# Keeping the PE busy with filler matmuls, one modulation unit moved into the first mixer stage, and a fused final norm with its stores issued from SP

A Trainium2 kernel in raw Bass, reviewed for correctness before it was run.

## The reference

~~~python
import math
import jax, jax.numpy as jnp
from jax import lax
import numpy as np
D_MODEL = 1024
BATCH = 1
SEQ = 128
DEPTH = 4
DEC_BATCH = 1
DEC_SEQ = 256
PAST_LEN = 128
GRID_W = 64
N_MIXERS = 3
N_A = (DEPTH + 2) // 3
N_B = (DEPTH + 1) // 3
N_C = DEPTH // 3
N_MOD = 9
D_FF = ((8 * D_MODEL // 3 + 127) // 128) * 128
EPS = 1e-6
H_A = D_MODEL // 128
DK_A = 128
DV_A = 128
INNER_A = H_A * DV_A
CONV_K = 5
CHUNK = 64
H_B = D_MODEL // 128
DH_B = 64
Q_BLOCK = 128
ROPE_BASE = 10000.0
POOL_WINDOWS = (2, 4, 8, 16)
POOL_GW = D_MODEL // 4
kernel_name = 'hybrid_diffusion_prefix_trunk_step'
F32 = jnp.float32
def _rms(x, g):
    xf = x.astype(F32)
    y = xf * lax.rsqrt(jnp.mean(xf * xf, axis=-1, keepdims=True) + EPS) * g.astype(F32)
    return y.astype(x.dtype)
def _l2(x):
    xf = x.astype(F32)
    return xf * lax.rsqrt(jnp.sum(xf * xf, axis=-1, keepdims=True) + EPS)
def _modulation(cond, w, b):
    m = jax.nn.silu(cond) @ w + b
    return m.reshape(cond.shape[0], 1, N_MOD, D_MODEL)
def _adanorm(x, g, shift, scale):
    return _rms(x, g) * (1.0 + scale) + shift
def _half_ffn(x, m, j0, g, wg, wu, wd):
    h = _adanorm(x, g, m[:, :, j0], m[:, :, j0 + 1])
    f = (jax.nn.silu(h @ wg) * (h @ wu)) @ wd
    return x + 0.5 * m[:, :, j0 + 2] * f
def _dwconv_centred(x, w):
    k, ch = w.shape
    return lax.conv_general_dilated(x, w[:, None, :].astype(x.dtype), window_strides=(1,),
                                    padding=[(k // 2, k // 2)],
                                    dimension_numbers=('NWC', 'WIO', 'NWC'),
                                    feature_group_count=ch)
def _chunk_gated_delta(q, k, v, g, beta, s0):
    b, l, h, dk = q.shape
    dv = v.shape[-1]
    n = l // CHUNK
    ch = lambda t: t.reshape(b, n, CHUNK, h, t.shape[-1]).transpose(1, 0, 3, 2, 4)
    cg = lambda t: t.reshape(b, n, CHUNK, h).transpose(1, 0, 3, 2)
    q, k, v = ch(q) * (dk ** -0.5), ch(k), ch(v)
    gcum = jnp.cumsum(cg(g), axis=-1)
    beta = cg(beta)
    idx = jnp.arange(CHUNK)
    incl = idx[:, None] >= idx[None, :]
    strict = idx[:, None] > idx[None, :]
    diff = gcum[..., :, None] - gcum[..., None, :]
    decay = jnp.where(incl, jnp.exp(jnp.where(incl, diff, 0.0)), 0.0)
    kb = k * beta[..., None]
    lmat = jnp.where(strict, jnp.einsum('nbhid,nbhjd->nbhij', kb, k) * decay, 0.0)
    amat = lmat + jnp.eye(CHUNK, dtype=F32)
    rhs = jnp.concatenate([v * beta[..., None], kb * jnp.exp(gcum)[..., None]], axis=-1)
    sol = lax.linalg.triangular_solve(amat, rhs, left_side=True, lower=True, unit_diagonal=True)
    u, w = sol[..., :dv], sol[..., dv:]
    attn = jnp.einsum('nbhid,nbhjd->nbhij', q, k) * decay
    qg = q * jnp.exp(gcum)[..., None]
    kd = k * jnp.exp(gcum[..., -1:] - gcum)[..., None]
    glast = jnp.exp(gcum[..., -1])
    def step(s, xs):
        u_i, w_i, attn_i, qg_i, kd_i, gl_i = xs
        v_new = u_i - jnp.einsum('bhcd,bhde->bhce', w_i, s)
        o = jnp.einsum('bhcd,bhde->bhce', qg_i, s) + jnp.einsum('bhij,bhje->bhie', attn_i, v_new)
        s = s * gl_i[..., None, None] + jnp.einsum('bhcd,bhce->bhde', kd_i, v_new)
        return s, o
    s_fin, o = lax.scan(step, s0, (u, w, attn, qg, kd, glast))
    o = o.transpose(1, 0, 3, 2, 4).reshape(b, l, h, dv)
    return o, s_fin
def _gated_deltanet(h, w_in, conv_w, a_log, dt_bias, norm_g, w_out, s0_f, s0_b):
    b, l, _ = h.shape
    proj = h @ w_in
    qkv = jax.nn.silu(_dwconv_centred(proj[..., :3 * INNER_A], conv_w))
    z = proj[..., 3 * INNER_A:4 * INNER_A].reshape(b, l, H_A, DV_A)
    ab = proj[..., 4 * INNER_A:].astype(F32).reshape(b, l, 2, 2, H_A)
    q = _l2(qkv[..., :INNER_A].reshape(b, l, H_A, DK_A))
    k = _l2(qkv[..., INNER_A:2 * INNER_A].reshape(b, l, H_A, DK_A))
    v = qkv[..., 2 * INNER_A:].astype(F32).reshape(b, l, H_A, DV_A)
    g = -jnp.exp(a_log.astype(F32)) * jax.nn.softplus(ab[:, :, :, 0] + dt_bias.astype(F32))
    beta = jax.nn.sigmoid(ab[:, :, :, 1])
    o_f, s_f = _chunk_gated_delta(q, k, v, g[:, :, 0], beta[:, :, 0], s0_f.astype(F32))
    rev = lambda t: jnp.flip(t, axis=1)
    o_b, s_b = _chunk_gated_delta(rev(q), rev(k), rev(v), rev(g[:, :, 1]), rev(beta[:, :, 1]),
                                  s0_b.astype(F32))
    o = o_f + rev(o_b)
    o = _rms(o, norm_g) * jax.nn.silu(z.astype(F32))
    y = o.reshape(b, l, INNER_A).astype(h.dtype) @ w_out
    return y, s_f, s_b
def _rope_1d(x, pos):
    nf = x.shape[-1] // 2
    inv = ROPE_BASE ** (-jnp.arange(nf, dtype=F32) / nf)
    ang = pos.astype(F32)[:, None] * inv
    cos = jnp.cos(ang)[None, :, None, None, :]
    sin = jnp.sin(ang)[None, :, None, None, :]
    xf = x.astype(F32)
    x1, x2 = xf[..., :nf], xf[..., nf:]
    return jnp.concatenate([x1 * cos - x2 * sin, x2 * cos + x1 * sin], axis=-1).astype(x.dtype)
def _axial_rope(x, row, col):
    half = x.shape[-1] // 2
    return jnp.concatenate([_rope_1d(x[..., :half], row), _rope_1d(x[..., half:], col)], axis=-1)
def _diff_qkv(h, w_qkv):
    b, l, _ = h.shape
    qkv = (h @ w_qkv).reshape(b, l, 3, H_B, 2, DH_B)
    return qkv[:, :, 0], qkv[:, :, 1], qkv[:, :, 2].reshape(b, l, H_B, 2 * DH_B)
def _diff_lambda(lam_p, lam_init):
    lp = lam_p.astype(F32)
    return jnp.exp(jnp.sum(lp[0] * lp[1])) - jnp.exp(jnp.sum(lp[2] * lp[3])) + lam_init
def _diff_attend(q, k, v, lam, lam_init, norm_g, w_out):
    b, lq = q.shape[:2]
    nb = lq // Q_BLOCK
    qb = jnp.moveaxis(q.reshape(b, nb, Q_BLOCK, H_B, 2, DH_B), 1, 0)
    scale = DH_B ** -0.5
    def blk(qi):
        s = jnp.einsum('bqhcd,bkhcd->bhcqk', qi, k).astype(F32) * scale
        p = jax.nn.softmax(s, axis=-1)
        a = (p[:, :, 0] - lam * p[:, :, 1]).astype(v.dtype)
        return jnp.einsum('bhqk,bkhe->bqhe', a, v)
    o = lax.map(blk, qb)
    o = jnp.moveaxis(o, 0, 1).reshape(b, lq, H_B, 2 * DH_B)
    o = _rms(o, norm_g) * (1.0 - lam_init)
    return o.reshape(b, lq, H_B * 2 * DH_B) @ w_out
def _pool_mixer(h, w_pool, scale):
    b, l, d = h.shape
    hf = h.astype(F32)
    cs = jnp.concatenate([jnp.zeros((b, 1, d), F32), jnp.cumsum(hf, axis=1)], axis=1)
    t = jnp.arange(l)
    parts = []
    for gi, win in enumerate(POOL_WINDOWS):
        sl = slice(gi * POOL_GW, (gi + 1) * POOL_GW)
        lo = jnp.clip(t - win // 2, 0, l)
        hi = jnp.clip(t + win // 2, 0, l)
        cnt = (hi - lo).astype(F32)[None, :, None]
        csg = cs[:, :, sl]
        parts.append((csg[:, hi] - csg[:, lo]) / cnt - hf[:, :, sl])
    dlt = jnp.stack(parts, axis=2)
    y = jnp.einsum('blgc,gce->blge', dlt, w_pool.astype(F32)).reshape(b, l, d) * scale.astype(F32)
    return y.astype(h.dtype)
def setup_inputs(seed: int = 0) -> dict:
    key = jax.random.key(seed)
    ks = iter(jax.random.split(key, 40))
    D = D_MODEL
    def nrm(shape, s=1.0):
        return jax.random.normal(next(ks), shape, F32) * s
    inp = {}
    inp['x_prompt'] = nrm((BATCH, SEQ, D))
    inp['x_sample'] = nrm((DEC_BATCH, DEC_SEQ, D))
    inp['state_a'] = nrm((DEC_BATCH, N_A, 2, H_A, DK_A, DV_A), 0.1)
    inp['cache_k'] = nrm((DEC_BATCH, N_B, PAST_LEN, H_B, 2 * DH_B))
    inp['cache_v'] = nrm((DEC_BATCH, N_B, PAST_LEN, H_B, 2 * DH_B))
    inp['c'] = nrm((DEC_BATCH, D))
    inp['c_ctx'] = nrm((D,))
    inp['w_mod'] = nrm((DEPTH, D, N_MOD * D), 0.5 * D ** -0.5)
    inp['b_mod'] = nrm((DEPTH, N_MOD * D), 0.01)
    inp['norm_g'] = 1.0 + nrm((DEPTH, 3, D), 0.02)
    inp['ffn_wg'] = nrm((DEPTH, 2, D, D_FF), D ** -0.5)
    inp['ffn_wu'] = nrm((DEPTH, 2, D, D_FF), D ** -0.5)
    inp['ffn_wd'] = nrm((DEPTH, 2, D_FF, D), D_FF ** -0.5)
    inp['a_w_in'] = nrm((N_A, D, 4 * INNER_A + 4 * H_A), D ** -0.5)
    inp['a_conv'] = nrm((N_A, CONV_K, 3 * INNER_A), CONV_K ** -0.5)
    a_val = jax.random.uniform(next(ks), (N_A, 2, H_A), F32, minval=1.0, maxval=16.0)
    inp['a_A_log'] = jnp.log(a_val)
    dt = jnp.exp(jax.random.uniform(next(ks), (N_A, 2, H_A), F32,
                                    minval=math.log(1e-3), maxval=math.log(1e-1)))
    inp['a_dt_bias'] = dt + jnp.log(-jnp.expm1(-dt))
    inp['a_norm_g'] = 1.0 + nrm((N_A, DV_A), 0.02)
    inp['a_w_out'] = nrm((N_A, INNER_A, D), INNER_A ** -0.5)
    inp['b_w_qkv'] = nrm((N_B, D, 3 * H_B * 2 * DH_B), D ** -0.5)
    inp['b_lam'] = nrm((N_B, 4, DH_B), 0.1)
    inp['b_norm_g'] = 1.0 + nrm((N_B, 2 * DH_B), 0.02)
    inp['b_w_out'] = nrm((N_B, H_B * 2 * DH_B, D), (H_B * 2 * DH_B) ** -0.5)
    inp['c_w_pool'] = nrm((N_C, 4, POOL_GW, POOL_GW), POOL_GW ** -0.5)
    inp['c_scale'] = 1.0 + nrm((N_C, D), 0.02)
    inp['final_g'] = 1.0 + nrm((D,), 0.02)
    return inp
def reference(x_prompt, x_sample, state_a, cache_k, cache_v, c, c_ctx, w_mod, b_mod, norm_g,
              ffn_wg, ffn_wu, ffn_wd, a_w_in, a_conv, a_A_log, a_dt_bias, a_norm_g, a_w_out,
              b_w_qkv, b_lam, b_norm_g, b_w_out, c_w_pool, c_scale, final_g):
    bp, lp, _ = x_prompt.shape
    bs, ls, _ = x_sample.shape
    rows = ls // GRID_W
    row_pos = jnp.repeat(jnp.arange(rows), GRID_W)
    col_pos = jnp.tile(jnp.arange(GRID_W), rows)
    xp, xs = x_prompt, x_sample
    new_sa, new_k, new_v = [], [], []
    for i in range(DEPTH):
        kind, slot = i % N_MIXERS, i // N_MIXERS
        mp = _modulation(c_ctx[None, :], w_mod[i], b_mod[i])
        ms = _modulation(c, w_mod[i], b_mod[i])
        xp = _half_ffn(xp, mp, 0, norm_g[i, 0], ffn_wg[i, 0], ffn_wu[i, 0], ffn_wd[i, 0])
        xs = _half_ffn(xs, ms, 0, norm_g[i, 0], ffn_wg[i, 0], ffn_wu[i, 0], ffn_wd[i, 0])
        hp = _adanorm(xp, norm_g[i, 1], mp[:, :, 3], mp[:, :, 4])
        hs = _adanorm(xs, norm_g[i, 1], ms[:, :, 3], ms[:, :, 4])
        if kind == 0:
            wa = (a_w_in[slot], a_conv[slot], a_A_log[slot], a_dt_bias[slot], a_norm_g[slot], a_w_out[slot])
            z0 = jnp.zeros((bp, H_A, DK_A, DV_A), F32)
            yp, s_f, s_b = _gated_deltanet(hp, *wa, z0, z0)
            ys, _, _ = _gated_deltanet(hs, *wa, state_a[:, slot, 0], state_a[:, slot, 1])
            new_sa.append(jnp.stack([s_f, s_b], axis=1))
        elif kind == 1:
            lam_init = 0.8 - 0.6 * math.exp(-0.3 * i)
            lam = _diff_lambda(b_lam[slot], lam_init)
            qp, kp, vp = _diff_qkv(hp, b_w_qkv[slot])
            yp = _diff_attend(qp, kp, vp, lam, lam_init, b_norm_g[slot], b_w_out[slot])
            qs, ks_, vs = _diff_qkv(hs, b_w_qkv[slot])
            qs = _axial_rope(qs, row_pos, col_pos)
            ks_ = _axial_rope(ks_, row_pos, col_pos)
            ck = cache_k[:, slot].reshape(bs, cache_k.shape[2], H_B, 2, DH_B).astype(ks_.dtype)
            k_all = jnp.concatenate([ks_, ck], axis=1)
            v_all = jnp.concatenate([vs, cache_v[:, slot].astype(vs.dtype)], axis=1)
            ys = _diff_attend(qs, k_all, v_all, lam, lam_init, b_norm_g[slot], b_w_out[slot])
            new_k.append(kp.reshape(bp, lp, H_B, 2 * DH_B))
            new_v.append(vp)
        else:
            yp = _pool_mixer(hp, c_w_pool[slot], c_scale[slot])
            ys = _pool_mixer(hs, c_w_pool[slot], c_scale[slot])
        xp = xp + mp[:, :, 5] * yp
        xs = xs + ms[:, :, 5] * ys
        xp = _half_ffn(xp, mp, 6, norm_g[i, 2], ffn_wg[i, 1], ffn_wu[i, 1], ffn_wd[i, 1])
        xs = _half_ffn(xs, ms, 6, norm_g[i, 2], ffn_wg[i, 1], ffn_wu[i, 1], ffn_wd[i, 1])
    y_prompt = _rms(xp, final_g)
    y_sample = _rms(xs, final_g)
    state_a_new = jnp.stack(new_sa, axis=1)
    cache_k_new = jnp.stack(new_k, axis=1)
    cache_v_new = jnp.stack(new_v, axis=1)
    return (y_prompt, y_sample, state_a_new, cache_k_new, cache_v_new)
_drawn_inputs = setup_inputs
def setup_inputs(seed=0):
    import zlib
    import numpy as np
    out = dict(_drawn_inputs(seed))
    spreads = {}
    factors = {'a_norm_g': 8.0, 'b_norm_g': 92.78, 'c_scale': 138.377, 'final_g': 21.105}
    for name, (base, spread) in spreads.items():
        noise = np.random.default_rng([zlib.crc32(name.encode()), seed]).standard_normal(out[name].shape)
        drawn = base * np.exp(spread * noise) if base else spread * noise
        out[name] = __import__('jax').numpy.asarray(drawn.astype(out[name].dtype))
    for name, factor in factors.items():
        out[name] = (out[name] * factor).astype(out[name].dtype)
    return out
~~~

## The kernel before

This version passed the check below.

Parts that the change does not touch are left out, as marked.

~~~python
import math
import numpy as np
import concourse.bass as bass
from concourse import mybir
from concourse.alu_op_type import AluOpType as ALU
F32 = mybir.dt.float32
F32R = mybir.dt.float32r
BF16 = mybir.dt.bfloat16
ACT = mybir.ActivationFunctionType
AX = mybir.AxisListType
P = 128
D = 1024
KT = D // P
DEPTH = 4
TP, TS = 128, 256
T = TP + TS
TC = T + 2
NT = T // P
D_FF = 2816
FT = D_FF // P
N_MOD = 9
EPS = 1e-6
HEADS = D // P
CONV = 5
PAST = 128
DH = 64
CHANNEL_SPANS = ((0, TP), (TP, T))
PART = KT * P
POOL_WINDOWS = (2, 4, 8, 16)
GROUP = 4
LEVELS = (4, 5, 6)
HALF = P // 2
FIRST, SECOND = slice(0, HALF), slice(HALF, P)
WAVES = 3
MAPS = 48
BLK = 16
AB = 4 * HEADS
MOD_TILES = 2
MOD_UNITS = N_MOD * KT // MOD_TILES
MOD_PROLOGUE = 2 * KT // MOD_TILES
MOD_FFN0, MOD_PER_FFN, MOD_FFN7 = 24, 18, 4
MOD_ON_PE = (1, 3, 5, 7)
MOD_ON_DVE = tuple(m for m in range(MOD_PROLOGUE) if m not in MOD_ON_PE)
MOD_AFTER_FFN0 = MOD_PROLOGUE + MOD_FFN0
assert MOD_AFTER_FFN0 + 6 * MOD_PER_FFN + MOD_FFN7 == DEPTH * MOD_UNITS
COL_NORM_G = 0
COL_MOD_B = COL_NORM_G + DEPTH * 3 * KT
COL_CONV = COL_MOD_B + DEPTH * N_MOD * KT
COL_A_NORM = COL_CONV + 2 * 24 * CONV
COL_B_NORM = COL_A_NORM + 2
COL_C_SCALE = COL_B_NORM + 1
COLS = COL_C_SCALE + KT
ROW_A_LOG, ROW_DT, ROW_LAM, ROWS = 0, 32, 64, 64 + 4 * DH
CONV_PAD = CONV // 2
CONV_W = CONV_PAD + TP + CONV_PAD + TS + CONV_PAD
CONV_OUT = CONV_W - 2 * CONV_PAD
CONV_PARTS = ((0, CONV_OUT // 2), (CONV_OUT // 2, CONV_OUT))
CONV_STEPS = (CONV - 1) * len(CONV_PARTS)
POOL_MEANS = P + 4 * TP + 4 * 2 * TS
SCRATCH_W = 392
LAM_INIT = 0.8 - 0.6 * math.exp(-0.3)
PROBS = 4
AT_NEG_MAX, AT_SUM, AT_RECIP, AT_SCALED, AT_LAM, AT_NEG_LAM, AT_NORM = 16, 24, 32, 40, 44, 46, 47
AT_PIECES = ((0, 0, HEADS), (1, 0, HEADS), (2, 0, GROUP), (2, GROUP, HEADS))
SQUARE_AT, SUM_AT, SCALE_AT = (12, 20, 23), (13, 21, 24), (16, 23, 26)
def first_mods():
    columns = [(m, i) for m in range(MOD_PROLOGUE, MOD_AFTER_FFN0) for i in range(2 * MOD_TILES)]
    upto = [0] + [3 + (len(columns) - 3) * j // (FT - 2) for j in range(FT - 1)] + [len(columns)]
    return [columns[lo:hi] for lo, hi in zip(upto, upto[1:])]
def weight_phases():
    mixers = (("a_in", 11, 3), ("a_out", 3, 2)), (("b_in", 8, 3), ("b_out", 3, 2)), (("c_in", 1, 2),)
    out = []
    for layer in range(DEPTH):
        out.append(("ffn", FT, 3, 2 * layer))
        out += [(name, units, last, layer) for name, units, last in mixers[layer % 3]]
        out.append(("ffn", FT, 3, 2 * layer + 1))
    return out
class Phase:
    def __init__(self, name, units, last_parts, index, before):
        self.name, self.units, self.last_parts, self.index = name, units, last_parts, index
        self.n0 = before.n0 + before.units if before else 0
        self.parts0 = before.parts0 + 3 * before.units - (3 - before.last_parts) if before else 0
        self.missing0 = 3 * self.n0 - self.parts0
class Unit:
    def __init__(self, phase, k, body=0):
        n = phase.n0 + k
        self.phase, self.k = phase, k
        self.n = n + 2 * body
        self.slot = n % 2
        self.landed = 16 * (n // 2 + body + self.slot)
        self.local = k + 2 * body
        self.parts_before = phase.parts0 + 3 * (k + 2 * body)
# ... lines 93 to 99 left out
def build(nc, inp, out, stages=3 * DEPTH):
# ... lines 101 to 136 left out
    NORMS = stages
# ... lines 138 to 144 left out
    top = [base]
    def place(name, shape, dtype=F32, at=None):
        size = int(np.prod(shape[1:])) * 4
        if at is None:
# ... lines 149 to 174 left out
    gate_dram = nc.dram_tensor("gate_dram", [1, 2 * D], F32).ap()
# ... lines 176 to 188 left out
    KB = 1024
# ... lines 190 to 225 left out
    W_S = wk[0:4]
    packed = lambda slots: [wk[s][:].rearrange("p (u h) c -> p u (h c)", u=2)[:, u].rearrange("p (h c) -> p h c", h=GROUP)
                            for s in slots for u in range(2)]
    P_C, P_B = packed((4, 5)), packed((6, 7))
    W_Y = wk[8:12]
    P_Y = packed((8, 9, 10, 11))[::2]
# ... lines 232 to 254 left out
    POOL_BANKS = ((6, 7), (1, 3))
    banks = nc.alloc_psum_tensor("bank", [P, 8, 512], F32)
    ps = [banks[:, i] for i in range(8)]
    BANK_GATE, BANK_UP = 6, 7
    FIRST_GATE, FIRST_UP = 4, 5
    NORM_BANK = (6, 7, 4, 5, 0, 1, 2, 3)
    BANK_RSTD = 7
    MOD_BANKS, MOD_TURNED_AT = (4, 5), MOD_TILES * P
# ... lines 263 to 266 left out
    PROJ_BANK = (6, 7, 5)
# ... lines 268 to 317 left out
    CONSTS, TABLES = 2, 3
# ... lines 319 to 326 left out
    def mod_needed(r, gate):
        return (3 * r + 2 + gate) * KT // MOD_TILES
    def mod_operand(m):
        if m < len(mod_first):
            return mod_first[m][:], mod_first_landed[m], 16
# ... lines 332 to 337 left out
    def mod_column(m, t, c):
        return mod_columns[:, bass.ds(MOD_TILES * m + t, 1), c:c + 1].rearrange("p t c -> p (t c)")
    def mod_one(eng, weights, landed, count, m, i):
        if i == 0:
            eng.wait_ge(landed, count)
        t, c = ((0, 0), (1, 0), (0, 1), (1, 1))[i]
        if not (isinstance(m, int) and m == 0 and i == 0):
            eng.wait_ge(*mod_count(m, i))
        eng.scalar_tensor_tensor(mod_junk[:], weights[:, t], 1.0, cond[:, c], ALU.mult, ALU.mult,
                                 accum_out=mod_column(m, t, c)).then_inc(mod_count(m, 1)[0], 1)
    def mod_unit(eng, weights, landed, count, m):
        for i in range(2 * MOD_TILES):
            mod_one(eng, weights, landed, count, m, i)
    def bodies(eng, count, body, unrolled=False):
        body(0, True, False)
        if unrolled:
# ... lines 354 to 366 left out
    CHUNK_OF = ((0, 0), (1, 2), (2, 1))
    MAP_ORDER = ((0, 0), (0, 1), (1, 0), (2, 0), (1, 1), (2, 1))
    N_MAP, N_DECAY = len(MAP_ORDER), 4 * len(MAP_ORDER)
# ... lines 370 to 376 left out
    W_V = [[of_wave(amap, w, j) for j in range(4)] for w in range(2)]
    first_sq = att[:, 0:HEADS]
    W_O = [None] + [[of_wave(att, w, j) for j in range(4)] for w in range(2)]
    OUT_ORDER = (2, 3, 0, 1)
    EVENTS = {
# ... lines 382 to 392 left out
    SM_X, SM_G, SM_GC, SM_TOTAL, SM_EG, SM_GLAST, SM_EKD, SM_NBEG, SM_BETA, SM_B, SM_ABS, SM_NSP = range(12)
    SM_GB, SM_NEG = SM_X, SM_ABS
# ... lines 395 to 413 left out
    def _(sp):
        def load_unit(unit):
            if not unit.first_two:
                if isinstance(unit.n, int):
                    ph = phase_of(unit.n - 2)
                    old = Unit(ph, unit.n - 2 - ph.n0)
                    sp.wait_ge(lo_ready, old.split_count(old.parts - 1))
                else:
                    sp.wait_ge(lo_ready, unit.parts_before - 3)
            ph = unit.phase
            width = sum(unit.width(q) for q in range(unit.parts))
# ... lines 425 to 435 left out
            else:
                src = inp["c_w"]
            sp.dma_start(dst, src).then_inc(raw_landed[unit.slot], 16)
        def load_mod(m, slot):
            if not (isinstance(m, int) and m < MOD_PROLOGUE + 2):
                sp.wait_ge(*mod_count(m - 1))
            src = inp["mod_w"][bass.ds(m, 1)].rearrange("u p c -> (u p) c")
            sp.dma_start(mod_raw[:, slot].rearrange("p t c -> p (t c)"), src).then_inc(mod_landed[slot], 16)
        def load_first_ffn(ph):
            load_unit(Unit(ph, 2))
            for j, columns in enumerate(first_mods()):
# ... lines 447 to 450 left out
                for m, i in columns:
                    if i == 2 * MOD_TILES - 1 and m + 2 < MOD_AFTER_FFN0:
                        load_mod(m + 2, m % 2)
        sp.dma_start(cond_row[:], inp["cond"]).then_inc(cond_in, 16)
        sp.dma_start(cond_cols, inp["cond_cols"]).then_inc(cond_in, 16)
        for m in range(MOD_PROLOGUE):
            dst, landed, _ = mod_operand(m)
            src = inp["mod_rows"][MOD_ON_PE.index(m)] if m in MOD_ON_PE else inp["mod_w"][m]
            sp.dma_start(dst.rearrange("p t c -> p (t c)"), src).then_inc(landed, 16)
        first_w = inp["ffn_w"][0, 0]
        sp.dma_start(raw[:, 0, 0], first_w[:, 0:PART]).then_inc(first_landed[0], 16)
        sp.dma_start(raw[:, 0, 1:3].rearrange("p q c -> p (q c)"), first_w[:, PART:3 * PART]).then_inc(first_landed[1], 16)
        load_unit(Unit(phases[0], 1))
        load_mod(MOD_PROLOGUE, 0)
        load_mod(MOD_PROLOGUE + 1, 1)
        for stage in range(NORMS):
            for ph in by_stage[stage]:
                if ph.name == "ffn" and ph.index == 0:
                    load_first_ffn(ph)
                elif ph.name == "ffn":
                    f = ph.index
                    def load_body(b, first, last):
                        if f in (1, 7) and first:
                            for d in range(2):
                                for quad in range(2):
                                    sp.wait_ge(w_dve[2 * d + quad], event("dve", 2 * d + quad, f // 7, 2, "o"))
                        if last:
                            load_unit(Unit(ph, ph.units - 2))
# ... lines 479 to 485 left out
                        if f == 5 and first:
                            sp.wait_ge(tr_ready, KT * 3)
                    bodies(sp, FT // 2, load_body, unrolled=f == 7)
                elif ph.name == "a_out":
                    a = ph.index // 3
                    for quad in range(2):
                        hs = heads_of(quad)
                        for d in range(2):
                            j = 2 * d + quad
                            sp.wait_ge(w_act[j], event("act", j, a, 0, "st"))
                            sp.dma_start(out["state"][a, d, hs].rearrange("h k v -> k h v"), state[:, d, hs]).then_inc(state_stored, 16)
                    sp.wait_ge(state_stored, 16 * (4 * a + 4))
                    for d in range(2):
                        sp.dma_start(state[:, d], inp["state_a"][a, d].rearrange("h k v -> k h v")).then_inc(state_in, 16)
                    for j in range(4):
                        sp.wait_ge(w_mm[j], event("mm", j, a, 2, "vn"))
                    load_unit(Unit(ph, 0))
                    load_unit(Unit(ph, 1))
                    load_unit(Unit(ph, 2))
                elif ph.name == "a_in":
                    def load_pair(b, first, last):
                        for u in range(2):
                            load_unit(Unit(ph, u, 0 if first else b))
                    if ph.index:
                        load_unit(Unit(ph, 0))
                    load_unit(Unit(ph, 1))
                    with sp.Fori(1, 4) as b:
                        load_pair(b, False, False)
                    for k in range(8, ph.units):
                        load_unit(Unit(ph, k))
                else:
                    for k in range(ph.units):
                        load_unit(Unit(ph, k))
        sp.wait_ge(stored, 16 * NT)
    @block.gpsimd
    def _(pool):
        steps = Steps(pool, pool_seq)
        pool.memset(ones[:], 1.0)
        pool.memset(bias_eps[:], EPS)
        pool.memset(gate_cols[:], 0.0)
        pool.memset(neg_half[:], -0.5).then_inc(pool_init, 1)
        pool.dma_start(cols[:], inp["cols"]).then_inc(consts_in, 16)
        pool.dma_start(ident[:], inp["ident"]).then_inc(consts_in, 16)
        for t in range(NT):
            src = inp["x_prompt"] if t == 0 else inp["x_sample"][(t - 1) * P:t * P]
            pool.dma_start(x[:, t], src).then_inc(x_in, 16)
        pool.wait_ge(pool_init, 1)
        def root(span, mean_of, ready):
            steps.settle(pool.tensor_scalar(rstd[:, span], sumsq[:, span], 1.0 / mean_of, EPS, ALU.mult, ALU.add))
            pool.tensor_tensor(rstd[:, span], rstd[:, span], neg_half[:, span], ALU.pow).then_inc(ready, 1)
        def norm_root(r, t):
            pool.wait_ge(sumsq_ready, NT * r + t + 1)
            root(slice(t, t + 1), D, rstd_ready)
        def residual_roots(r):
            for t in range(NT):
                norm_root(r + 1, t)
        def gate_store(r):
            pool.wait_ge(turned_ready, r + 1)
            if r:
                pool.wait_ge(gate_landed, 16 * r)
            for b in range(4):
                dst = gate_dram.rearrange("o (j b i) -> o b j i", b=4, i=32)[0, b]
                pool.dma_start(dst, gate_turned[32 * b:32 * b + 2 * KT]).then_inc(gate_written, 16)
        def gate_load(r):
            pool.wait_ge(gate_written, 64 * (r + 1))
# ... lines 551 to 557 left out
        def load_means():
            pool.wait_ge(*mod_count(MOD_AFTER_FFN0 + 4 * MOD_PER_FFN))
            pool.dma_start(pool_means[:], inp["pool_means"]).then_inc(means_in, 16)
        def attention(layer):
# ... lines 562 to 566 left out
        def delta_net(layer):
            a = layer // 3
            pool.wait_ge(xT_ready, xT_base(3 * layer + 1) + KT)
            pool.memset(scratch[:, 0:2], 0.0).then_inc(pad_zero, 1)
            pool.wait_ge(*mod_count(MOD_AFTER_FFN0 + a * 6 * MOD_PER_FFN))
            pool.dma_start(dn_const[:], inp["dn_const"]).then_inc(mask_in, 16)
            pool.wait_ge(mask_in, 16 * (a + 1))
# ... lines 574 to 610 left out
            attended(range(2))
            def scaled_values(j, w, dst):
                d, quad = divmod(j, 2)
                c = CHUNK_OF[w][d]
                pool.tensor_tensor(dst, dn_v[:, c, heads_of(quad)], small(SM_BETA, c, d, quad), ALU.mult).then_inc(w_pool[j], 1)
            def spread_next(w):
                for compact, tiles in ((cc, P_C), (bc, P_B)):
# ... lines 618 to 625 left out
            for w in range(1, WAVES):
# ... lines 627 to 629 left out
                if w == 2:
                    for j in range(4):
                        pool.wait_ge(w_dve[j], event("dve", j, a, 1, "o"))
                    pool.tensor_tensor(first_sq, dn_o[:, 0], dn_o[:, 0], ALU.mult).then_inc(c0_sq, 1)
                    pool.wait_ge(o_sum, 5 * a + 1)
                    root(slice(0, HEADS), P, o_root)
                    pool.wait_ge(o_root, 5 * a + 1)
                    r = rstd[:, 0:HEADS].rearrange("p (h o) -> p h o", o=1).to_broadcast([P, HEADS, P])
                    pool.tensor_tensor(dn_o[:, 0], dn_o[:, 0], r, ALU.mult).then_inc(c0_scaled, 1)
                for j in range(4):
                    d, quad = divmod(j, 2)
# ... lines 641 to 645 left out
                    else:
                        other = 2 * (1 - d) + quad
                        pool.wait_ge(w_act[j], event("act", j, a, 2, "qs"))
                        pool.wait_ge(w_dve[other], event("dve", other, a, 1, "o"))
                        pool.tensor_tensor(W_O[2][j], W_O[2][j], dn_o[:, CHUNK_OF[2][d], heads_of(quad)], ALU.add).then_inc(w_pool[j], 1)
                if w == 1:
                    spread_next(1)
            for n, j in enumerate(OUT_ORDER):
                d, quad = divmod(j, 2)
                at = HEADS * CHUNK_OF[2][d] + GROUP * quad
                pool.wait_ge(o_sum, 5 * a + n + 2)
                root(slice(at, at + GROUP), P, o_root)
        for r in range(NORMS):
            kind = ("ffn", "abca"[r // 3], "ffn")[r % 3]
            if r == 0:
                for t in range(NT):
                    norm_root(0, t)
                pool.dma_start(tri[:], inp["tri"]).then_inc(tables_in, 16)
                pool.dma_start(rope_tab[:], inp["rope_tab"]).then_inc(tables_in, 16)
                pool.dma_start(rows[:], inp["rows"].to_broadcast([P, ROWS])).then_inc(tables_in, 16)
            if r == 6:
                load_means()
            if kind == "a":
                delta_net(r // 3)
            gate_store(r)
            gate_load(r)
            if kind == "b":
                attention(r // 3)
                mixer_root()
            if r == NORMS - 1:
                pool.wait_ge(res_prod, 6 * (NORMS - 1))
                pool.dma_start(final_row[:], inp["final_g"].to_broadcast([P, D])).then_inc(final_in, 16)
            residual_roots(r)
        for t in range(NT):
            pool.wait_ge(y_ready, t + 1)
            dst = out["y_prompt"] if t == 0 else out["y_sample"][(t - 1) * P:t * P]
            pool.dma_start(dst, xhat[:, t]).then_inc(stored, 16)
    @block.scalar
    def _(act):
        steps = Steps(act, act_seq)
        def round_part(unit, q):
            if q >= unit.parts:
                return
            if isinstance(unit.n, int) and unit.n == 0:
                act.wait_ge(first_landed[min(q, 1)], 16)
            elif q == 0:
                act.wait_ge(raw_landed[unit.slot], unit.landed)
            if not unit.first_two:
                which, count = release(unit, q)
                act.wait_ge(part_done[which], count)
            w = unit.width(q)
            act.activation(split_hi[:, unit.slot, q, 0:w], raw[:, unit.slot, q, 0:w], ACT.Copy).then_inc(hi_ready, 1)
        def round_unit(unit):
            for q in range(3):
                round_part(unit, q)
        act.wait_ge(cond_in, 32)
        act.activation(cond_cols, cond_cols, ACT.Silu).then_inc(cond_ready, 1)
        for i in range(4):
            act.wait_ge(cond_spread, i + 1)
            act.activation(cond[:, i // 2, 512 * (i % 2):512 * (i % 2) + 512], ps[i][:], ACT.Silu).then_inc(cond_ready, 1)
        def copy_mod_row(i):
            act.wait_ge(mod_mm, i + 1)
            act.activation(mod_rows[:, i], ps[MOD_BANKS[i % 2]][0:2, 0:MOD_TILES * P], ACT.Copy).then_inc(mod_row_copied, 1)
        copy_mod_row(0)
        copy_mod_row(1)
# ... lines 711 to 720 left out
        def square(r, t):
            act.wait_ge(*added(r - 1, t))
            act.activation(xhat[:, t], x[:, t], ACT.Square, accum_out=sumsq[:, t:t + 1]).then_inc(sumsq_ready, 1)
        def ffn_norm(r, f):
            if r:
# ... lines 726 to 867 left out
        def delta_net(layer):
            a = layer // 3
            def decay(n, dst, c, d, quad, which):
                act.wait_ge(decay_mm, N_DECAY * a + n + 1)
                for h in range(GROUP):
# ... lines 873 to 1045 left out
    def _(dve):
# ... lines 1047 to 1272 left out
        def delta_net(layer):
# ... lines 1274 to 1319 left out
            def normalised(n):
# ... lines 1321 to 1323 left out
                r = rstd[:, HEADS * t + heads.start:HEADS * t + heads.stop].rearrange("p (h o) -> p h o", o=1).to_broadcast([P, GROUP, P])
                dve.tensor_tensor(dn_o[:, t, heads], dn_o[:, t, heads], r, ALU.mult).then_inc(o_scaled, 1)
            for w in range(WAVES):
                def mm(j, name):
# ... lines 1328 to 1366 left out
                if w == 0:
                    for quad in range(2):
                        mm(quad, "oi")
                        dve.tensor_copy(dn_o[:, 0, heads_of(quad)], bank(quad)).then_inc(w_dve[quad], 1)
                if w == 1:
                    for j in range(4):
# ... lines 1373 to 1375 left out
                        dve.wait_ge(w_pool[j], event("pool", j, a, 1, "gl"))
                        dve.tensor_tensor(state[:, d, hs], state[:, d, hs], bank(4 + j), ALU.add).then_inc(w_dve[j], 1)
                for n, j in enumerate(OUT_ORDER if w else ()):
                    d, quad = divmod(j, 2)
# ... lines 1380 to 1384 left out
                    else:
                        dve.wait_ge(w_pool[j], event("pool", j, a, 2, "add"))
                    dve.tensor_tensor(dn_o[:, CHUNK_OF[w][d], heads_of(quad)], W_O[w][j], bank(j), ALU.add).then_inc(w_dve[j], 1)
            squares_summed(2)
            squares_summed(3)
# ... lines 1390 to 1428 left out
        def attention(ph, out_ph):
# ... lines 1430 to 1447 left out
            for i in range(items + 4):
                if i < items:
                    par, slot, keys = i % 2, i % PROBS, P if i < HEADS else T
                    dve.wait_ge(score_done, i + 1)
                    m = at_small[:, AT_NEG_MAX + 2 * slot:AT_NEG_MAX + 2 * slot + 2]
                    dve.tensor_reduce(m, banks[:, 4 * par:4 * par + 2, 0:keys], AX.X, ALU.max, negate=True).then_inc(max_done, 1)
                if 1 <= i <= items:
                    j = i - 1
# ... lines 1456 to 1482 left out
        def rotate():
            dve.wait_ge(qkv_copied, 6 * NT)
            groups = D // DH
            for t in range(1, NT):
                cos = rope_tab[:, t - 1, 0:1].to_broadcast([P, groups, DH])
                sin = rope_tab[:, t - 1, 1].rearrange("p (o b i f) -> p o b i f", o=1, b=2, i=2)
                for v in (at_q, at_k):
# ... lines 1490 to 1497 left out
                    dve.tensor_tensor(v[:, t], rope_a[:], rope_b[:], ALU.add).then_inc(roped, 1)
                    dve.wait_ge(roped, 2 * (t - 1) + (1 if v is at_q else 2))
        def pooling(ph):
            layer = ph.index
            r = 3 * layer + 1
            par, v0 = vec_of(r)
            nxt = following(Unit(ph, 0))
            dve.tensor_scalar(neg_shift, modv[:, par, v0:v0 + KT], -1.0, None, ALU.mult).then_inc(neg_shift_ready, 1)
            dve.wait_ge(neg_shift_ready, 1)
            for k in range(KT + 1):
# ... lines 1508 to 1527 left out
            if m == 0:
                dve.wait_ge(cond_ready, 5)
            mod_unit(dve, *mod_operand(m), m)
        dve.wait_ge(consts_in, 16 * CONSTS)
        rest_part(Unit(phases[0], 0), 0)
        dve.wait_ge(mod_turned, len(MOD_ON_PE))
        for b, bank in enumerate(MOD_BANKS):
            at = 2 * MOD_TILES * (1 + 2 * b)
            of_pe = modv[:, 0].rearrange("p (u w) c -> p u (w c)", w=4 * MOD_TILES)[:, 0:2, at:at + 2 * MOD_TILES]
            turned_of = ps[bank][:, MOD_TURNED_AT:MOD_TURNED_AT + 4 * MOD_TILES].rearrange("p (u w) -> p u w", u=2)
            ins = dve.tensor_copy(of_pe, turned_of)
        steps.settle(ins)
        for r in range(NORMS):
            phs = by_stage[r]
            kind = phs[0].name[0]
            if r == 0:
                scales(0)
            if kind == "f":
                ffn_norm(r, phs[0].index)
                ffn(phs[0], r)
            else:
                norm(r)
            if r == 1:
                dve.wait_ge(tables_in, 16 * TABLES)
            if kind == "a":
                proj_a(phs[0])
                delta_net(r // 3)
                tail(r // 3, "a", phs[1])
            if kind == "b":
                attention(phs[0], phs[1])
                tail(r // 3, "b", phs[1])
            if kind == "c":
                pooling(phs[0])
            if r + 1 < NORMS and kind in "bc":
                scales(r + 1)
            residual(r, Unit(phs[-1], phs[-1].units - 1))
        dve.wait_ge(rstd_ready, NT * NORMS + NT)
        dve.wait_ge(final_in, 16)
        for t in range(NT):
            steps.settle(dve.tensor_scalar(xhat[:, t], x[:, t], rstd[:, t:t + 1], None, ALU.mult))
            dve.tensor_tensor(xhat[:, t], xhat[:, t], final_row[:], ALU.mult).then_inc(y_ready, 1)
    @block.tensor
    def _(pe):
        def three(out, w_hi, w_lo, a_hi, a_lo, start, stop, weights_stationary=True):
            pairs = ((w_hi, a_hi), (w_hi, a_lo), (w_lo, a_hi))
            for i, (w, a) in enumerate(pairs if weights_stationary else ((w_hi, a_hi), (w_lo, a_hi), (w_hi, a_lo))):
                lhsT, rhs = (w, a) if weights_stationary else (a, w)
                ins = pe.matmul(out, lhsT, rhs, start=start and i == 0, stop=stop and i == 2)
            return ins
        def ffn_norm(r, f):
            if r == 0:
                pe.wait_ge(x_in, 16 * NT)
            for t in range(NT):
                if r:
                    pe.wait_ge(*added(r - 1, t))
                for k in range(KT):
                    at = (t - 1) * P
                    dst = turned(k, 1)[:, at:at + P] if t else turned(k, 0)
                    ins = pe.transpose(dst, x[:, t, k * P:(k + 1) * P], ident[:])
                    if t == 0 and k % 4 == 3:
                        ins.then_inc(tr_first, 1)
                    if t == NT - 1 and k % 2:
                        ins.then_inc(tr_rest, 1)
        def rstd_rows(r, f):
            pe.wait_ge(rdiag_ready, NT * (f + 1))
            pe.matmul(ps[BANK_RSTD][:, 0:T], ones[:], rstd_diag[:].rearrange("p t c -> p (t c)"), start=True, stop=True).then_inc(rstd_mm, 1)
        def norm(r):
            if r // 3 == 2:
# ... lines 1596 to 1602 left out
        def ffn(ph, r):
# ... lines 1604 to 1606 left out
            def first_gate(unit):
# ... lines 1608 to 1621 left out
                ins.then_inc(part_done[0], 1)
            def down(unit, par, count, first, last, tiles=range(NT)):
                pe.wait_ge(hid_done, count)
                for t in tiles:
                    for half in range(2):
# ... lines 1627 to 1668 left out
        def proj_a(ph):
# ... lines 1670 to 1691 left out
            for k in range(8, ph.units):
                unit = Unit(ph, k)
                for q in (2, 0, 1) if k == ph.units - 1 else range(3):
                    i = 3 * k + q
                    if i < 4 * HEADS:
                        tile(i, i, unit, q)
                        for e in (2 * (i - 24), 2 * (i - 24) + 1):
                            pe.wait_ge(sq_ready, 16 * a + e + 1)
                            if e >= 2:
                                pe.wait_ge(r_ready, 16 * a + e - 1)
                            pe.matmul(ps[e % 2][:, 0:T], ones[:], scratch[:, e % 2, 0:T], start=True, stop=True).then_inc(ss_done, 1)
                        if k == ph.units - 1 and q == 0:
                            pe.wait_ge(ab_rows_ready, a + 1)
# ... lines 1705 to 1720 left out
            pe.matmul(ps[4][:, 48:96], ones[:], dn_small[:, SM_G].rearrange("p c d h -> p (c d h)"),
                      start=True, stop=True).then_inc(gc_done, 1)
        def turn_tokens(a, tiles):
            for h in tiles:
# ... lines 1725 to 1734 left out
        def delta_net(layer):
# ... lines 1736 to 1738 left out
            def k_of(c, head):
                return qkvz[:, HEADS + head, c * P:(c + 1) * P]
            def four(bank, lhsT, rhs):
                for h in range(GROUP):
                    ins = pe.matmul(ps[bank][:, h * P:(h + 1) * P], lhsT(h), rhs(h), start=True, stop=True)
                return ins
            def quarter(bank, rows_of, lhsT, rhs):
                for h in range(GROUP):
                    out_of = ps[bank][rows_of, h * HALF:(h + 1) * HALF]
                    ins = pe.matmul(out_of, lhsT(h), rhs(h), start=True, stop=True)
                return ins
            def diagonal(bank, lhsT, rhs, halves_of=(FIRST, SECOND)):
                for h in range(GROUP):
                    for half in halves_of:
# ... lines 1753 to 1803 left out
            pe.wait_ge(small_ready, a + 1)
            pe.matmul(ps[7][:, 0:HALF], ident[:], block_mask, start=True, stop=True).then_inc(mask_copied, 1)
            for w in range(WAVES):
                dv = lambda j, name, at=w: pe.wait_ge(w_dve[j], event("dve", j, a, at, name))
# ... lines 1808 to 1875 left out
                        po(j, "vb")
                    four(j if w else 4 + j, lambda h: W_S[j][:, h], lambda h: W_Y[j][:, h]).then_inc(w_mm[j], 1)
                for j in range(4 if w < 2 else 0):
                    d, quad = divmod(j, 2)
                    dv(j, "vs")
                    four(4 + j, lambda h: dn_k[:, CHUNK_OF[w][d], GROUP * quad + h], lambda h: W_V[w][j][:, h]).then_inc(w_mm[j], 1)
                pe.wait_ge(att_done, 2 * N_MAP * a + (2 * N_MAP if w else 4))
                if w == 0:
                    for quad in range(2):
                        for h in range(GROUP):
                            for d in range(2):
                                j = 2 * d + quad
                                ins = pe.matmul(ps[quad][:, h * P:(h + 1) * P], att[:, map_at(0, d, quad) + h], W_Y[j][:, h],
                                                start=d == 0, stop=d == 1)
                        ins.then_inc(w_mm[quad], 1)
                else:
                    for j in OUT_ORDER:
                        ac(j, "vn")
                        i = map_at(w, j // 2, j % 2)
                        four(j, lambda h: att[:, i + h], lambda h: W_Y[j][:, h]).then_inc(w_mm[j], 1)
        def tail(layer, out_ph, o):
            m = tail_index(layer)
            if o is dn_o:
                pe.wait_ge(c0_scaled, layer // 3 + 1)
            def turn(h):
                if h % GROUP == 0:
                    if o is dn_o:
                        pe.wait_ge(o_scaled, 4 * (layer // 3) + 3 + h // GROUP)
                    else:
                        pe.wait_ge(ohat_ready, NT + h // GROUP)
                if o is at_o and h == 1:
                    pe.wait_ge(ao_copied, NT * HEADS)
                if h >= 2:
                    pe.wait_ge(on_ready, HEADS * layer + h - 1)
                for t in range(NT):
                    ins = pe.transpose(ps[6 + h % 2][:, t * P:(t + 1) * P], o[:, t, h], ident[:])
                ins.then_inc(otr_ready, 1)
            turn(0)
            turn(1)
            for k in range(HEADS):
                unit, q = Unit(out_ph, k // 3), k % 3
                pe.wait_ge(oT_ready, oT_base(layer) + k + 1)
                pe.wait_ge(lo_ready, unit.split_count(q))
                for t in range(NT):
                    tok = slice(t * P, (t + 1) * P)
                    for half in range(2):
                        c = slice(512 * half, 512 * half + 512)
                        ins = three(ps[2 * t + half][:], split_hi[:, unit.slot, q, c], split_lo[:, unit.slot, q, c],
                                    xT_hi[:, k, tok], xT_lo[:, k, tok], k == 0, k == HEADS - 1, weights_stationary=False)
                    if k == HEADS - 1 and t < NT - 1:
                        ins.then_inc(sub_done, 1)
                ins.then_inc(part_done[q], 1)
                if k + 2 < HEADS:
                    turn(k + 2)
        def attention(ph):
            xb = xT_base(3 * ph.index + 1)
            for k in range(ph.units):
                unit = Unit(ph, k)
                pe.wait_ge(lo_ready, unit.split_count(2))
                for t in range(NT):
                    if NT * k + t >= 3:
                        pe.wait_ge(qkv_copied, NT * k + t - 2)
                    tok = slice(t * P, (t + 1) * P)
                    for kk in range(KT):
# ... lines 1940 to 2032 left out
        def mod_row(i):
            weights, landed, count = mod_operand(MOD_ON_PE[i])
            w = weights.rearrange("p t c -> p (t c)")
            pe.wait_ge(landed, count)
            if i >= 2:
                pe.wait_ge(mod_row_copied, i - 1)
            for k in range(KT):
                ins = pe.matmul(ps[MOD_BANKS[i % 2]][0:2, 0:MOD_TILES * P], cond_cols[:, 2 * k:2 * k + 2], w[:, MOD_TILES * P * k:MOD_TILES * P * (k + 1)],
                                start=k == 0, stop=k == KT - 1)
            ins.then_inc(mod_mm, 1)
        def turn_mod_row(i):
            pe.wait_ge(mod_row_copied, i + 1)
            for t in range(MOD_TILES):
                at = MOD_TURNED_AT + 2 * MOD_TILES * (i // 2) + 2 * t
                ins = pe.transpose(ps[MOD_BANKS[i % 2]][:, at:at + 2], mod_rows[:, i, P * t:P * (t + 1)], ident[0:2, 0:2])
            ins.then_inc(mod_turned, 1)
        pe.wait_ge(pool_init, 1)
        pe.wait_ge(cond_in, 32)
        for i in range(4):
            pe.matmul(ps[i][:], ones[0:1, :], cond_row[:, 512 * i:512 * (i + 1)], start=True, stop=True).then_inc(cond_spread, 1)
        pe.wait_ge(cond_ready, 5)
        mod_row(0)
        mod_row(1)
        pe.wait_ge(consts_in, 16 * CONSTS)
        turn_mod_row(0)
        ffn_norm(0, 0)
        mod_row(2)
        turn_mod_row(1)
        turn_mod_row(2)
        mod_row(3)
        turn_mod_row(3)
        for r in range(NORMS):
            phs = by_stage[r]
            kind = phs[0].name[0]
            if r == 1:
                pe.wait_ge(tables_in, 16 * TABLES)
            if kind == "f":
                if r:
                    ffn_norm(r, phs[0].index)
                ffn(phs[0], r)
            else:
                norm(r)
            if kind == "a":
                proj_a(phs[0])
                delta_net(r // 3)
                tail(r // 3, phs[1], dn_o)
            if kind == "b":
                attention(phs[0])
                tail(r // 3, phs[1], at_o)
            if kind == "c":
                pooling(phs[0])
    block.__exit__(None, None, None)
def shape_constants():
    i, j = np.meshgrid(np.arange(P), np.arange(P), indexing="ij")
    forward = (i <= j).astype(np.float32)
    tri = np.stack([forward, forward.T], axis=1)
# ... lines 2089 to 2158 left out
OUTS = (("y_prompt", (TP, D)), ("y_sample", (TS, D)), ("state", (2, 2, HEADS, P, P)), ("cache_k", (TP, D)), ("cache_v", (TP, D)))
def program(nc, arrays, stages=3 * DEPTH):
    inp = {n: nc.dram_tensor(n, list(v.shape), F32, kind="ExternalInput").ap() for n, v in arrays.items()}
    out = {n: nc.dram_tensor("out_" + n, list(s), F32, kind="ExternalOutput").ap() for n, s in OUTS}
# ... lines 2163 to 2174 left out
~~~

## The change

The change trims idle time at the start, around the delta-net output projection and at the end. Filler identity matmuls keep the PE clock up while it waits after the prologue and in the delta-net `tail`. The last modulation unit of the first FFN moves to the start of the first mixer stage on the vector engine, which shortens the FFN's last steps. The final RMS scaling becomes one `scalar_tensor_tensor` per token tile, started as soon as that tile's `rstd` is ready, and SP rather than GpSimd stores the result.

~~~diff
--- before.py
+++ after.py
@@ -63,10 +63,10 @@
 AT_NEG_MAX, AT_SUM, AT_RECIP, AT_SCALED, AT_LAM, AT_NEG_LAM, AT_NORM = 16, 24, 32, 40, 44, 46, 47
 AT_PIECES = ((0, 0, HEADS), (1, 0, HEADS), (2, 0, GROUP), (2, GROUP, HEADS))
 SQUARE_AT, SUM_AT, SCALE_AT = (12, 20, 23), (13, 21, 24), (16, 23, 26)
 def first_mods():
-    columns = [(m, i) for m in range(MOD_PROLOGUE, MOD_AFTER_FFN0) for i in range(2 * MOD_TILES)]
-    upto = [0] + [3 + (len(columns) - 3) * j // (FT - 2) for j in range(FT - 1)] + [len(columns)]
+    columns = [(m, i) for m in range(MOD_PROLOGUE, MOD_AFTER_FFN0 - 1) for i in range(2 * MOD_TILES)]
+    upto = [0] + [3 + (len(columns) - 3) * j // (FT - 3) for j in range(FT - 2)] + [len(columns)] * 2
     return [columns[lo:hi] for lo, hi in zip(upto, upto[1:])]
 def weight_phases():
     mixers = (("a_in", 11, 3), ("a_out", 3, 2)), (("b_in", 8, 3), ("b_out", 3, 2)), (("c_in", 1, 2),)
     out = []
@@ -515,8 +515,12 @@
                         load_unit(Unit(ph, k))
                 else:
                     for k in range(ph.units):
                         load_unit(Unit(ph, k))
+        for t in range(NT):
+            sp.wait_ge(y_ready, t + 1)
+            dst = out["y_prompt"] if t == 0 else out["y_sample"][(t - 1) * P:t * P]
+            sp.dma_start(dst, xhat[:, t]).then_inc(stored, 16)
         sp.wait_ge(stored, 16 * NT)
     @block.gpsimd
     def _(pool):
         steps = Steps(pool, pool_seq)
@@ -675,12 +679,8 @@
             if r == NORMS - 1:
                 pool.wait_ge(res_prod, 6 * (NORMS - 1))
                 pool.dma_start(final_row[:], inp["final_g"].to_broadcast([P, D])).then_inc(final_in, 16)
             residual_roots(r)
-        for t in range(NT):
-            pool.wait_ge(y_ready, t + 1)
-            dst = out["y_prompt"] if t == 0 else out["y_sample"][(t - 1) * P:t * P]
-            pool.dma_start(dst, xhat[:, t]).then_inc(stored, 16)
     @block.scalar
     def _(act):
         steps = Steps(act, act_seq)
         def round_part(unit, q):
@@ -1548,8 +1548,9 @@
             else:
                 norm(r)
             if r == 1:
                 dve.wait_ge(tables_in, 16 * TABLES)
+                mod_unit(dve, *mod_operand(MOD_AFTER_FFN0 - 1), MOD_AFTER_FFN0 - 1)
             if kind == "a":
                 proj_a(phs[0])
                 delta_net(r // 3)
                 tail(r // 3, "a", phs[1])
@@ -1560,13 +1561,12 @@
                 pooling(phs[0])
             if r + 1 < NORMS and kind in "bc":
                 scales(r + 1)
             residual(r, Unit(phs[-1], phs[-1].units - 1))
-        dve.wait_ge(rstd_ready, NT * NORMS + NT)
         dve.wait_ge(final_in, 16)
         for t in range(NT):
-            steps.settle(dve.tensor_scalar(xhat[:, t], x[:, t], rstd[:, t:t + 1], None, ALU.mult))
-            dve.tensor_tensor(xhat[:, t], xhat[:, t], final_row[:], ALU.mult).then_inc(y_ready, 1)
+            dve.wait_ge(rstd_ready, NT * NORMS + t + 1)
+            dve.scalar_tensor_tensor(xhat[:, t], x[:, t], rstd[:, t:t + 1], final_row[:], ALU.mult, ALU.mult).then_inc(y_ready, 1)
     @block.tensor
     def _(pe):
         def three(out, w_hi, w_lo, a_hi, a_lo, start, stop, weights_stationary=True):
             pairs = ((w_hi, a_hi), (w_hi, a_lo), (w_lo, a_hi))
@@ -1896,10 +1896,15 @@
         def tail(layer, out_ph, o):
             m = tail_index(layer)
             if o is dn_o:
                 pe.wait_ge(c0_scaled, layer // 3 + 1)
+            def keep_running(bank, count):
+                for _ in range(count):
+                    pe.matmul(ps[bank][:, 0:P], ident[:], ident[:], start=True, stop=True)
             def turn(h):
                 if h % GROUP == 0:
+                    if o is dn_o and h == 0:
+                        keep_running(7, 20)
                     if o is dn_o:
                         pe.wait_ge(o_scaled, 4 * (layer // 3) + 3 + h // GROUP)
                     else:
                         pe.wait_ge(ohat_ready, NT + h // GROUP)
@@ -1911,8 +1916,10 @@
                     ins = pe.transpose(ps[6 + h % 2][:, t * P:(t + 1) * P], o[:, t, h], ident[:])
                 ins.then_inc(otr_ready, 1)
             turn(0)
             turn(1)
+            if o is dn_o:
+                keep_running(5, 12)
             for k in range(HEADS):
                 unit, q = Unit(out_ph, k // 3), k % 3
                 pe.wait_ge(oT_ready, oT_base(layer) + k + 1)
                 pe.wait_ge(lo_ready, unit.split_count(q))
@@ -2060,8 +2067,10 @@
         turn_mod_row(1)
         turn_mod_row(2)
         mod_row(3)
         turn_mod_row(3)
+        for _ in range(14):
+            pe.matmul(ps[MOD_BANKS[0]][:, 0:P], ident[:], ident[:], start=True, stop=True)
         for r in range(NORMS):
             phs = by_stage[r]
             kind = phs[0].name[0]
             if r == 1:
~~~

## The check

The check is the build for the chip, then a run in the instruction-level simulator with its race detector on. The run must end, and the outputs must be finite and agree with the reference within bounds. The ways it can end:

A. it passes
B. a data race: two accesses to the same memory (SBUF, PSUM or DRAM) that nothing orders, a PSUM bank conflict among them
C. a semaphore race: a wait that different increments can meet, or an increment or clear that is not ordered with a wait and can change what the wait sees
D. deadlock or hang: instructions wait on each other for ever, whether the build finds the cycle, the simulator stops, or the run times out
E. NaN or inf turns up in an output or on the way
F. wrong values: finite, but they differ from the reference by more than the check allows
G. a read of memory that was never written or still holds another tile's data, or an access out of bounds
H. the build refuses the kernel: no space, an operand or instruction that the hardware rules do not allow, or a check of the builder such as low-precision accumulation
I. the chip stops the program with an error

## The review, before the run

**Prologue fillers (least trusted).** After `turn_mod_row(3)` the PE runs 14 matmuls into `ps[MOD_BANKS[0]][:, 0:P]`, which is bank 4, columns 0–127.

- Bank 4 also holds the turned modulation rows. `MOD_TURNED_AT` is 256, and units i=0 and i=2 fill columns 256–263.
- Their reader is DVE: `dve.wait_ge(mod_turned, len(MOD_ON_PE))`, then `dve.tensor_copy(of_pe, turned_of)` for banks 4 and 5.
- The fourth `mod_turned` increment comes from the transpose directly in front of the fillers. It therefore releases DVE's read of bank 4 just as the PE starts writing that bank. Nothing makes the fillers wait for the copy.
- The bytes are disjoint (0–127 against 256–263), so no value is overwritten. `start=True` clears written-bits, not data; `mod_row(2)` already did so over quadrant 0 of bank 4 after `turn_mod_row(0)`.
- The bank and partitions are the same. The Trainium skill's PSUM page says a PE write and a VectorE read of one bank and quadrant collide even on disjoint columns.
- Overlap in time is likely. DVE has little left but `rest_part(Unit(phases[0], 0), 0)` before this wait, and 14 fp32 matmuls last far longer than a semaphore hop.
- Previously the PE's next write here was `FIRST_GATE` (bank 4) in `ffn`. That presumably waits for normalised activations that DVE makes after the copy.
- ACT's read of bank 4 in `copy_mod_row(2)` is safe: `turn_mod_row(2)` waits for `mod_row_copied` to reach 3.

**Tail fillers.** `keep_running(7, 20)` runs before the `o_scaled` wait.
- DVE's late reads in wave 2 are `bank(j)`, banks 0–3.
- Bank 7's wave-1 state result is read by DVE before wave 2 can use the state.
- A wave-2 `qs` copy by ACT may use banks 4–7. The PE has already passed `ac(j, "vn")` for every j, which covers it if `qs` precedes `vn` on ACT. Those lines are not shown, so some risk stays.
- `keep_running(5, 12)` follows the `o_scaled` wait. Bank 5 is next written by `three(...)` with `start` at k=0, in PE order. Banks 6 and 7, which hold the transposes, are avoided.

**First-FFN schedule.** Columns cover m=8..30, so 23·4=92.
- `upto` has 1+20+2=23 entries, giving 22 lists; j=19 reaches 3+89=92 and the last two are empty.
- A step still holds at most five columns.
- SP's `m + 2 < MOD_AFTER_FFN0` still loads unit 31, at m=29.

**Unit 31 on DVE at r=1.**
- It is first needed by `scales(2)`: `mod_needed(2, 0)` = 32. DVE runs it before `proj_a`.
- Unit 32's load waits for `mod_count(31)`, and it goes to the other slot.
- GpSimd's `dn_const` load waits for `mod_count(32)`, so that overlay is covered. There is no cycle, since DVE needs only a load SP has already issued.
- `scratch` is cleared after `xT_ready` alone. An alias of `mod_junk` or `mod_raw` with anything written early in `proj_a` and not ordered after DVE's work on unit 31 would race; the placement is not shown.

**Final norm.**
- `rstd_ready` rises once per tile in order, so `NT * NORMS + t + 1` names tile t.
- Its chain through `sumsq_ready` orders ACT's junk write to `xhat[:, t]` before DVE's write.
- Operands start at partition 0, `rstd[:, t:t+1]` is a per-partition scalar, and the multiplication order is unchanged.

**Stores.** SP waits `y_ready` at t+1 before each store and `stored` at 16·NT once at the end. Three DMAs give exactly 48, and the GpSimd copies are removed.

**Build and numerics.** The fillers use fp32 `ident`, available after `consts_in`, with 128 output columns. Nothing reads the filler results.

Chances: A 0.27, B 0.61, C 0.02, D 0.04, E 0.01, F 0.02, G 0.01, H 0.01, I 0.01.

Forecast: B.

## The result

The version failed with a data race.

~~~text
PsumBankConflict: PSUM bank conflict (core 0): DVE READ(bank) and the earlier PE WRITE(bank) both use PSUM bank 4, partitions 0-31, and nothing orders them: the earlier instruction is PE instruction #77 and engine DVE is only synchronized with PE instructions through #68. Two engines may not access one 2048-byte PSUM bank within the same 32-partition quadrant at the same time, reads included and whether or not their bytes overlap (here partitions 0-127 on PE and 0-127 on DVE): the bank is one single-ported RAM per partition and the hardware does not arbitrate. On trn2 the NEFF runs to completion and NRT reports TRAINIUM_NC_ERROR_TYPE_PSUM_COLLISION (NRT_EXEC_COMPLETED_WITH_ERR, code 1004), a colliding read can return corrupted data and a colliding Activation or DVE write is mostly dropped; measured for every pairing of a PE write, an Activation read or write and a DVE read or write in one block, clean across quadrants and across banks. Order the two with a semaphore wait, or put them on different banks. (neuron-cc's scheduler fences such pairs, in a pass concourse does not run; Tile serializes the accesses to each PSUM bank.)
Prior Instruction I-10966 :  PE Matmult out=[dt.float32@bank_set+2048:[[4096, 128], [1, 128]]] in=[dt.float32@ident_55_set:[[128, 128], [1, 128]], dt.float32@ident_55_set:[[128, 128], [1, 128]]] start_tensor_calc=True stop_tensor_calc=True tile_size=(128, 128) tile_position=(0, 0) 
Current Instruction I-5016 : DVE TensorCopy wait:S[mod_turned]>=4 out=[dt.float32@modv_62_set+4:[[576, 128], [16, 2], [1, 4]]] in=[dt.float32@bank_set+2304:[[4096, 128], [1, 8]]] 
~~~

## The repair

A later version passed the same check. Against the failing version:

~~~diff
--- before.py
+++ after.py
@@ -2062,20 +2062,18 @@
         mod_row(1)
         pe.wait_ge(consts_in, 16 * CONSTS)
         turn_mod_row(0)
         ffn_norm(0, 0)
         mod_row(2)
         turn_mod_row(1)
         turn_mod_row(2)
         mod_row(3)
         turn_mod_row(3)
-        for _ in range(14):
-            pe.matmul(ps[MOD_BANKS[0]][:, 0:P], ident[:], ident[:], start=True, stop=True)
         for r in range(NORMS):
             phs = by_stage[r]
             kind = phs[0].name[0]
             if r == 1:
                 pe.wait_ge(tables_in, 16 * TABLES)
             if kind == "f":
                 if r:
                     ffn_norm(r, phs[0].index)
                 ffn(phs[0], r)
~~~

## Why

**The fault** is the loop added after `turn_mod_row(3)`:

`pe.matmul(ps[MOD_BANKS[0]][:, 0:P], ident[:], ident[:], start=True, stop=True)`

`MOD_BANKS` is `(4, 5)`, so all 14 matmuls write bank 4. DVE still has to read that bank. The turned modulation rows of i=0 and i=2 lie there from column `MOD_TURNED_AT` = 256, and DVE takes them out with `ins = dve.tensor_copy(of_pe, turned_of)` after `dve.wait_ge(mod_turned, len(MOD_ON_PE))`.

**Addresses.** The tool's PE output starts at `bank_set+2048`, which is 4 × 512: bank 4, column 0, 128 columns. The DVE input starts at `bank_set+2304`, 256 further on: columns 256–263, the copy for `b` = 0. The bytes are disjoint, but the bank and partitions are the same.

**Order.** The PE matmuls and transposes before the loop can be counted:

- `cond_spread`: 4
- `mod_row(0)` and `mod_row(1)`: 8 + 8
- `turn_mod_row(0)`: 2
- `ffn_norm(0, 0)`: 3 × 8 = 24
- `mod_row(2)`: 8
- `turn_mod_row(1)` and `turn_mod_row(2)`: 2 + 2
- `mod_row(3)`: 8
- `turn_mod_row(3)`: 2

The sum is 68. Counted from 1, #68 is the transpose that gives `mod_turned` its fourth increment, so the wait `S[mod_turned]>=4` synchronizes DVE exactly through #68. The fillers are then #69 to #82, and #77 is the ninth. No wait stands between #68 and the fillers, and the fillers wait for nothing from DVE. The semaphore that releases DVE's read therefore also marks the point from which the PE overwrites another part of the same bank.

**The repair** deletes those two lines and changes nothing else. No filler write to bank 4 is left beside DVE's copy, so this is a cure. The cost is the warm-up that the loop was to give. The repaired version passed, so whatever order the kernel already had between DVE's copy and the PE's next write to bank 4 satisfies the check. The lines that give that order are left out, so they cannot be quoted.

The rest of the change had no part in this failure. The `keep_running` calls in `tail`, the shifted `first_mods`, unit 31 on DVE, the fused final norm and the stores from SP are all in the version that passed.

**Not settled.** The report names the ninth filler rather than the first. That fits nine fillers having been recorded when DVE read, but the message does not say how it picks the earlier instruction. Making the PE wait on a semaphore that DVE raises after the copy should also order the pair (not run), but the PE would then stand idle for part of the time the fillers were meant to cover.

## On a chip

Yes, if the accesses overlap in time: the Trainium skill's PSUM page reports measurements on trn2 in which a TensorE write and a VectorE read of one bank and quadrant raised the collision error even on disjoint columns, and colliding reads mostly returned wrong data. Here that could corrupt the modulation columns of the bank-4 units in `modv`. The overlap itself was not measured on a chip for this kernel.

## The review in hindsight

The review forecast B and named the pair the tool reported: the fillers in bank 4 against DVE's copy of the turned rows. The deciding step was noticing that the last `mod_turned` increment "comes from the transpose directly in front of the fillers", so the wait that frees DVE cannot cover them. It then set aside the disjoint columns as no defence, because the conflict is per bank and quadrant.

It also gave "Overlap in time is likely" and the filler length as support, which bears on a chip. The report rests on missing order ("nothing orders them"), and the code shows that without any estimate of time. The doubts it left open about the `tail` fillers and the `scratch` overlay did not come true in the repaired version, which kept those lines.

## What to carry to other kernels

Filler matmuls whose results nobody reads are still PSUM writes. For each one, list every engine that may still read or write that bank and quadrant, and find the wait that orders the filler after that access, or that access after the filler; disjoint columns do not help. A semaphore raised by an instruction in front of the filler covers only work up to that instruction, so a reader released by it is free to run beside the filler unless another wait orders the two.
